# A change to a kernel

A Trainium2 kernel in Tile. Each change is traced through the code before it is run; then its result is given, and at the end why.

## The inputs

From the reference program:

~~~python
D_MODEL = 1024
BATCH = 1
SEQ = 256
DEPTH = 2
MEM_LEN = 256
EPS = 1e-6
D_FF = 2816
CONV_WIDTH = 3
CONV_CH = D_MODEL // 2
SWA_HEADS = 8
SWA_KV_HEADS = 2
SWA_HEAD_DIM = 64
WINDOW = 128
MOBA_HEADS = 8
MOBA_KV_HEADS = 4
MOBA_HEAD_DIM = D_MODEL // MOBA_HEADS
MOBA_BLOCK = 256
MOBA_TOPK = 3
MOBA_Q_CHUNK = 16
REL_BUCKETS = 32
REL_MAX_DIST = 128
REL_HEADS = SWA_HEADS
XA_HEADS = 4
XA_HEAD_DIM = 128
XA_W = XA_HEADS * XA_HEAD_DIM
N_EVEN = (DEPTH + 1) // 2
N_ODD = DEPTH // 2
SWA_Q_W = SWA_HEADS * SWA_HEAD_DIM
SWA_KV_W = SWA_KV_HEADS * SWA_HEAD_DIM
EVEN_IN = 3 * CONV_CH + SWA_Q_W + 2 * SWA_KV_W
EVEN_MIX = CONV_CH + SWA_Q_W
MOBA_Q_W = MOBA_HEADS * MOBA_HEAD_DIM
MOBA_KV_W = MOBA_KV_HEADS * MOBA_HEAD_DIM
ODD_IN = MOBA_Q_W + 2 * MOBA_KV_W
kernel_name = 'hybrid_shortconv_swa_moba_macaron'
_drawn_inputs = setup_inputs
def setup_inputs(seed: int = 0) -> dict:
    key = jax.random.key(seed)
    ks = jax.random.split(key, 32)
    f32 = jnp.float32
    def w(k, shape, fan_in):
        return jax.random.normal(k, shape, f32) * fan_in ** -0.5
    def gain(k, shape):
        return 1.0 + 0.02 * jax.random.normal(k, shape, f32)
    return {
        'x': jax.random.normal(ks[0], (BATCH, SEQ, D_MODEL), f32),
        'mem': jax.random.normal(ks[1], (BATCH, MEM_LEN, D_MODEL), f32),
        'ffn1_norm': gain(ks[2], (DEPTH, D_MODEL)),
        'ffn1_w_gate': w(ks[3], (DEPTH, D_MODEL, D_FF), D_MODEL),
        'ffn1_w_up': w(ks[4], (DEPTH, D_MODEL, D_FF), D_MODEL),
        'ffn1_w_down': w(ks[5], (DEPTH, D_FF, D_MODEL), D_FF),
        'mix_norm': gain(ks[6], (DEPTH, D_MODEL)),
        'ev_w_in': w(ks[7], (N_EVEN, D_MODEL, EVEN_IN), D_MODEL),
        'ev_conv_w': w(ks[8], (N_EVEN, CONV_WIDTH, CONV_CH), CONV_WIDTH),
        'ev_sinks': 0.5 * jax.random.normal(ks[9], (N_EVEN, SWA_HEADS), f32),
        'ev_w_out': w(ks[10], (N_EVEN, EVEN_MIX, D_MODEL), EVEN_MIX),
        'od_w_in': w(ks[11], (N_ODD, D_MODEL, ODD_IN), D_MODEL),
        'od_w_out': w(ks[12], (N_ODD, MOBA_Q_W, D_MODEL), MOBA_Q_W),
        'rel_bias': 0.2 * jax.random.normal(ks[13], (REL_BUCKETS, REL_HEADS), f32),
        'xa_norm': gain(ks[14], (DEPTH, D_MODEL)),
        'xa_w_q': w(ks[15], (DEPTH, D_MODEL, XA_W), D_MODEL),
        'xa_w_kv': w(ks[16], (DEPTH, D_MODEL, 2 * XA_W), D_MODEL),
        'xa_w_o': w(ks[17], (DEPTH, XA_W, D_MODEL), XA_W),
        'mem_norm': gain(ks[18], (D_MODEL,)),
        'ffn2_norm': gain(ks[19], (DEPTH, D_MODEL)),
        'ffn2_w_gate': w(ks[20], (DEPTH, D_MODEL, D_FF), D_MODEL),
        'ffn2_w_up': w(ks[21], (DEPTH, D_MODEL, D_FF), D_MODEL),
        'ffn2_w_down': w(ks[22], (DEPTH, D_FF, D_MODEL), D_FF),
        'final_norm': gain(ks[23], (D_MODEL,)),
    }
def setup_inputs(seed=0):
    import zlib
    import numpy as np
    out = dict(_drawn_inputs(seed))
    spreads = {}
    factors = {'ffn1_norm': 4.157,
     'ev_sinks': 5.402,
     'xa_norm': 8.0,
     'mem_norm': 8.0,
     'ffn2_norm': 6.158,
     'final_norm': 2.901}
    for name, (base, spread) in spreads.items():
        noise = np.random.default_rng([zlib.crc32(name.encode()), seed]).standard_normal(out[name].shape)
        drawn = base * np.exp(spread * noise) if base else spread * noise
        out[name] = __import__('jax').numpy.asarray(drawn.astype(out[name].dtype))
    for name, factor in factors.items():
        out[name] = (out[name] * factor).astype(out[name].dtype)
    return out
~~~

## The kernel

This version passes the check below. Parts that the changes do not touch are left out, as marked.

~~~python
import heapq
import math
from collections import deque
from contextlib import ExitStack
from itertools import chain
import numpy as np
import concourse.bacc as bacc
import concourse.bass as bass
import concourse.tile as tile
from concourse import mybir
from concourse.bass_utils import run_bass_kernel_spmd
from concourse.masks import make_identity
F32 = mybir.dt.float32
F32R = mybir.dt.float32r
AF = mybir.ActivationFunctionType
ALU = mybir.AluOpType
AX = mybir.AxisListType
PSUM = bass.MemoryType.PSUM
DRAM = bass.MemoryType.DRAM
P = 128
D = 1024
KT = D // P
S = 256
FF = 2816
FT = FF // P
DEPTH = 2
EPS = 1e-6
NEG = -1e30
BUCKETS = 32
MAX_DIST = 128
WINDOW = 128
WARM = 8
BLK = 8
CHUNK = 16
SIDE = 4
FIRST = KT * SIDE
STEP = S + SIDE * P
NTILES = 4 * (2 * KT * FT + FT * KT) + KT * 18 + KT * KT + KT * 16 + KT * KT + 2 * (KT * 12 + 4 * KT)
NORMS = ["ffn1_norm", "mix_norm", "xa_norm", "ffn2_norm"]
VCOL = {(n, l): (i * DEPTH + l) * KT for i, n in enumerate(NORMS) for l in range(DEPTH)}
VCOL["mem_norm"] = len(NORMS) * DEPTH * KT
VCOL["conv"] = VCOL["mem_norm"] + KT
VCOL["sinks"] = VCOL["conv"] + 3 * 4
NVEC = VCOL["sinks"] + 8
class Stream:
    AHEAD_BLOCKS = 4
    AHEAD_CHUNKS = 3
    BUFS = 5
    def __init__(self, nc, pool, first, src):
        self.nc, self.pool, self.first, self.src = nc, pool, first, src
        self.order = []
        self.raw, self.split = {}, {}
        self.n_loaded = FIRST // BLK
        self.n_split = 0
        self.due = deque()
        self.n_due = 0
        self.fine = False
        self.part = None
        self.ahead = 2
        self.pin = None
    def _raw(self):
        return self.pool.tile([P, CHUNK * P], F32, name="raw", bufs=4)
    def load_first(self, x, xT):
        rows = []
        for k in range(KT):
            if k % 2 == 0:
                t = self.raw[k // 2] = self._raw()
            o = k % 2 * STEP
            if k % 2 == 0 and k > 0:
                self.nc.sync.dma_start(x[:, k:k + 2], xT[:, k:k + 2])
            cuts = (0, S + P, STEP) if k == 0 else (0, STEP) if k == 1 else (S, STEP)
            for i, j in zip(cuts, cuts[1:]):
                (self.nc.scalar if k == 1 else self.nc.sync).dma_start(t[:, o + i:o + j], self.first[k][:, i:j])
            rows.append(t[:, o:o + S] if k < 2 else x[:, k])
        self.nc.sync.dma_start(x[:, :2], xT[:, :2])
        return rows
    def chunk_of(self, b):
        if b * BLK < FIRST:
            return b, (S, STEP + S)
        c, o = divmod(b * BLK - FIRST, CHUNK)
        return FIRST // BLK + c, (o * P, (o + BLK // 2) * P)
    def _load_to(self, n):
        while self.n_loaded < min(n, FIRST // BLK + (NTILES - FIRST) // CHUNK):
            c = self.n_loaded
            t = self.raw[c] = self._raw()
            self.nc.sync.dma_start(t, self.src[c - FIRST // BLK])
            self.n_loaded += 1
    def _due_to(self, n):
        while self.n_due < min(n, NTILES // BLK):
            self.due.append(self.n_due)
            self.n_due += 1
    def begin(self):
        b = self.due.popleft()
        c, (left, right) = self.chunk_of(b)
        self._load_to(c + 1)
        hi = self.pool.tile([P, BLK * P], F32R, name="whi", bufs=self.BUFS)
        lo = self.pool.tile([P, BLK * P], F32R, name="wlo", bufs=self.BUFS)
        self.split[b] = (hi, lo)
        self.split.pop(b - self.BUFS, None)
        self.n_split = b + 1
        return hi, lo, self.raw[c], left, right
    def piece(self, block, i, j):
        hi, lo, raw, left, right = block
        o = left + i * P if i < BLK // 2 else right + (i - BLK // 2) * P
        src, at = raw[:, o:o + (j - i) * P], slice(i * P, j * P)
        for ins in (self.nc.scalar.activation(hi[:, at], src, AF.Copy),
                    self.nc.vector.tensor_tensor(lo[:, at], src, hi[:, at].bitcast(F32), op=ALU.subtract)):
            if self.pin:
                self.pin(ins)
    def step(self):
        if self.part:
            self.piece(self.part, BLK // 2, BLK)
            self.part = None
        elif self.due:
            self.part = self.begin()
            self.piece(self.part, 0, BLK // 2)
    def fill(self):
        if self.part:
            self.step()
        if not self.due:
            return
        block = self.begin()
        cuts = (0, BLK // 2, BLK) if self.fine else (0, BLK)
        for i, j in zip(cuts, cuts[1:]):
            self.piece(block, i, j)
    def flush(self):
        while self.due or self.part:
            self.fill()
    def take(self, name, layer, row, col, n=1, rows=1):
        i = len(self.order)
        for k in range(n):
            at = k % 2 * P
            self.order.append((name, layer, row, col + k * P, 1) if n == 1 else
                              (name, layer, row, col + 2 * at + k // 2, 2) if rows == 1 else
                              (name, layer, row + at, col + k // 2, 2))
        b, o = divmod(i, BLK)
        assert o + n <= BLK and n in (1, 4)
        self._load_to(self.chunk_of(b)[0] + 1 + self.AHEAD_CHUNKS)
        self._due_to(b + 1 + self.ahead)
        while self.n_split <= b:
            self.fill()
        if self.part and self.n_split == b + 1 and o + n > BLK // 2:
            self.step()
        hi, lo = self.split[b]
        return hi[:, o * P:(o + n) * P], lo[:, o * P:(o + n) * P]
class Order:
    def __init__(self):
        self.t = 0.0
        self.tasks = []
        self.n = 0
        self.kept = False
    def after(self, delay, fn, cost):
        heapq.heappush(self.tasks, (self.t + delay, self.n, fn, cost))
        self.n += 1
    def run(self, fillers):
        fillers = deque(fillers)
        while self.tasks or fillers:
            if self.tasks and self.tasks[0][0] <= self.t:
                self._task()
                continue
            ready = fillers[0][0]() if fillers else math.inf
            if ready <= self.t or (fillers and not self.tasks):
                _, fn, cost = fillers.popleft()
                self.t = max(self.t, ready if ready < math.inf else self.t)
                self.t += cost
                fn()
            elif self.tasks and self.tasks[0][0] <= ready:
                self.t = self.tasks[0][0]
                self._task()
            else:
                self.t = ready
    def _task(self):
        _, _, fn, cost = heapq.heappop(self.tasks)
        self.t += cost
        fn()
def always():
    return 0.0
def paired(t):
    return t.rearrange("p (b a) -> p a b", b=2)
def halves(t):
    return t.rearrange("p (b a) -> p b a", b=2)
def unpaired(ps):
    return ps.rearrange("p (a b) -> p b a", b=2)
class Split:
    def __init__(self, t):
        v = t.rearrange("p (b m a) -> p b m a", b=2, m=2)
        self.v, self.hi, self.lo = v, v[:, :, 0], v[:, :, 1]
        self.both = paired(t)
        self.high, self.low = self.both[:, :P], self.both[:, P:]
def build(nc, tc, ctx, a):
    consts = ctx.enter_context(tc.tile_pool(name="consts", bufs=1))
    wpool = ctx.enter_context(tc.tile_pool(name="wpool", bufs=1))
    act = ctx.enter_context(tc.tile_pool(name="act", bufs=1))
    psum = ctx.enter_context(tc.tile_pool(name="psum", bufs=1, space=PSUM))
    dram = ctx.enter_context(tc.tile_pool(name="dram", bufs=1, space=DRAM))
    def acc_tile():
        return psum.tile([P, 512], F32, name="acc", bufs=4)
    def sc_tile():
        return psum.tile([P, 512], F32, name="sc", bufs=2)
    def tr_tile():
        return psum.tile([P, 512], F32, name="tr", bufs=2)
    def w1():
        return act.tile([P, S], F32, name="w1", bufs=8)
    def w2():
        return act.tile([P, 512], F32, name="w2", bufs=6)
    def p2():
        return act.tile([P, 512], F32R, name="p2", bufs=4)
    x = consts.tile([P, KT, S], F32, name="x")
    vecs = consts.tile([P, NVEC], F32, name="vecs")
    warm = consts.tile([P, P], F32, name="warm")
    nc.vector.memset(warm, 0.0)
    ws = Stream(nc, wpool, a["w0"], a["w"])
# ... lines 213 to 215 left out
    ident = consts.tile([P, P], F32, name="ident")
    make_identity(nc, ident)
    ones = consts.tile([P, 1], F32, name="ones")
    nc.gpsimd.memset(ones, 1.0)
    mhalf = consts.tile([P, 2], F32, name="mhalf")
    nc.gpsimd.memset(mhalf, -0.5)
    nc.scalar.activation(act.tile([P, 2], F32, name="ms", bufs=2), warm[:, :2], AF.Silu)
    pt = tr_tile()
    for _ in range(WARM):
        nc.tensor.matmul(pt[:, :P], warm, warm, start=True, stop=True)
    pe = Order()
    def col(key, k):
        c = VCOL[key] + k
        return vecs[:, c:c + 1]
    class Normed:
        pass
    def new_normed(key, name, n_bufs, keep=False):
        n = Normed()
        n.key = key
        n.x = [None] * KT
        n.name, n.n_bufs = name, n_bufs
        n.acc = None
        n.ready = False
        n.waiting = []
        n.keep = keep
        return n
    def normed_tile(n, k, src, stream=None):
        g = col(n.key, k)
        n.x[k] = x2 = Split(act.tile([P, 2 * S], F32R, name=n.name, bufs=n.n_bufs))
        nc.scalar.activation(x2.hi, halves(src), AF.Copy, scale=g)
        nc.vector.scalar_tensor_tensor(x2.lo, halves(src), g, x2.hi.bitcast(F32), op0=ALU.mult, op1=ALU.subtract)
        if stream is not None:
            squares(n, k, stream)
    def keep(ins):
        return tc.keep_in_program_order(ins) if pe.kept else ins
    def squares(n, k, stream, pairs=KT - 2):
        if k < pairs:
            if k % 2 == 0:
                return
            sq = w2()
            keep(nc.scalar.activation(sq, stream[:, k - 1:k + 1].rearrange("p k s -> p (k s)"), AF.Square))
            if k == 1:
                n.acc = sq
            else:
                keep(nc.vector.tensor_tensor(n.acc, n.acc, sq, op=ALU.add))
            if k == pairs - 1:
                two, n.acc = n.acc, act.tile([P, S], F32, name="sqacc", bufs=2)
                keep(nc.vector.tensor_tensor(n.acc, two[:, :S], two[:, S:], op=ALU.add))
        else:
            sq = act.tile([P, S], F32, name="sq", bufs=1)
            nc.scalar.activation(sq, stream[:, k], AF.Square)
            nc.vector.tensor_tensor(n.acc, n.acc, sq, op=ALU.add)
    def norm_scale(n, delay=2300, unpin=False, wide=True, turn=True):
        def sums():
            pt = tr_tile()
            ms = act.tile([P, 2], F32, name="ms", bufs=2)
            for t in range(2):
                part = n.acc[:, t * P:(t + 1) * P]
                if turn:
                    nc.tensor.transpose(pt[:, t * P:(t + 1) * P], part, ident)
                else:
                    keep(nc.tensor.matmul(pt[:, t:t + 1], part, ones, start=True, stop=True))
            if turn:
                nc.vector.tensor_reduce(ms, halves(pt[:, :S]), axis=AX.X, op=ALU.add)
            keep(nc.vector.tensor_scalar(ms, ms if turn else pt[:, :2], 1.0 / D, EPS, op0=ALU.mult, op1=ALU.add))
            n.rcol = act.tile([P, 2], F32, name="rcolm" if n.keep else "rcol", bufs=1 if n.keep else 2)
            nc.gpsimd.tensor_tensor(n.rcol, ms, mhalf, op=ALU.pow)
            pe.after(*((2900 if pe.kept else 2200, spread, 120) if wide else (1400, known, 0)))
        def spread():
            pt = tr_tile()
            for t in range(2):
                keep(nc.tensor.transpose(pt[:, t * P:(t + 1) * P], n.rcol[:, t:t + 1].to_broadcast([P, P]), ident))
            n.rbc = act.tile([P, S], F32, name="rbcm" if n.keep else "rbc", bufs=1 if n.keep else 2)
            keep(nc.scalar.activation(n.rbc, pt[:, :S], AF.Copy))
            known()
        def known():
            n.ready = True
            ws.fine = False
            if unpin:
                ws.pin = None
            if pe.kept:
                pe.kept, ws.ahead = False, ws.AHEAD_BLOCKS
            for fn in n.waiting:
                fn()
            n.waiting = []
        pe.after(delay, sums, 250)
    def when_scaled(n, fn):
        if n.ready:
            fn()
        else:
            n.waiting.append(fn)
    def mm(ps, w, x2, start, stop):
        keep(nc.tensor.matmul(ps, w[0], x2.both, start=start, stop=False))
        keep(nc.tensor.matmul(ps[:, :S], w[1], x2.high, start=False, stop=stop))
    def mm_narrow(ps, w, x2, start, stop):
        nc.tensor.matmul(ps[:, :S], w[0], x2.high, start=start, stop=False)
        nc.tensor.matmul(ps[:, :S], w[0], x2.low, start=False, stop=False)
        nc.tensor.matmul(ps[:, :S], w[1], x2.high, start=False, stop=stop)
    def join(out, ps):
        keep(nc.scalar.activation(halves(out), unpaired(ps[:, S:]), AF.Copy))
        keep(nc.vector.tensor_tensor(halves(out), unpaired(ps[:, :S]), halves(out), op=ALU.add))
        return out
    def group(name, layer, c, n, evac, scaled=True):
        cell = []
        def part(ks):
            def go():
                if ks[0] == 0:
                    cell.append(acc_tile())
                ps = cell[0]
                for k in ks:
                    mm_narrow(ps, ws.take(name, layer, k * P, c), n.x[k], k == 0, k == KT - 1)
                if ks[-1] == KT - 1:
                    src = unpaired(ps[:, :S])
                    if not scaled:
                        evac(src)
                        return
                    if not n.ready:
                        src = halves(w1())
                        nc.scalar.activation(src, unpaired(ps[:, :S]), AF.Copy)
                    when_scaled(n, lambda: evac(src))
            return always, go, len(ks) * 327
        return [part(range(4)), part(range(4, 8))]
    def group_tok(name, layer, c, n, evac):
        ps = []
        def part(ks):
            def go():
                if ks[0] == 0:
                    ps.extend(acc_tile() for _ in range(2))
                for k in ks:
                    wh, wl = (paired(w) for w in ws.take(name, layer, k * P, c, 4))
                    for t in range(2):
                        xh, xl = (n.x[k].v[:, t, h] for h in range(2))
                        nc.tensor.matmul(ps[t], xh, wh, start=k == 0, stop=False)
                        nc.tensor.matmul(ps[t], xh, wl, start=False, stop=False)
                        nc.tensor.matmul(ps[t], xl, wh, start=False, stop=k == KT - 1)
                if ks[-1] == KT - 1:
                    when_scaled(n, lambda: evac(ps))
            return always, go, len(ks) * 1300
        return [part(range(k, k + 2)) for k in range(0, KT, 2)]
    def add_to_x(j, part, nxt):
        nc.vector.tensor_tensor(halves(x[:, j]), part, halves(x[:, j]), op=ALU.add)
        normed_tile(nxt, j, x[:, j], x)
    def split_into(x2, src):
        nc.scalar.activation(x2.hi, src, AF.Copy)
        nc.vector.tensor_tensor(x2.lo, src, x2.hi.bitcast(F32), op=ALU.subtract)
        return x2
    def h_tile():
        return Split(act.tile([P, 2 * S], F32R, name="h", bufs=FT))
    def split_tile(src):
        return split_into(h_tile(), src)
    def split_all(parts):
        for hi, _, src in parts:
            nc.scalar.activation(hi, src, AF.Copy)
        for hi, lo, src in parts:
            nc.vector.tensor_tensor(lo, src, hi.bitcast(F32), op=ALU.subtract)
    def to_tokens(out):
        tok = dram.tile([S, D], F32, name="tok")
        to = tok.rearrange("(c i) (k p j) -> p k i c j", i=32, p=4, j=32)
        for k in range(0, KT, 2):
            t = act.tile([P, 2 * S], F32, name="q2", bufs=2)
            tc.keep_in_program_order(nc.vector.transpose(t, x[:, k:k + 2].rearrange("p k s -> p (k s)")))
            for p in range(4):
                for i in range(2):
                    tc.keep_in_program_order(nc.gpsimd.dma_start(
                        to[p, k + i], t[32 * p:32 * p + 32, i * S:(i + 1) * S].rearrange("i (c j) -> i c j", j=32)))
        nc.gpsimd.dma_start(out, tok.rearrange("(u q) f -> q u f", u=2))
    def ffn(which, layer, n, nxt, first=False, last=False):
        h = [None] * FT
        cur = {}
        def gates():
            for f in range(SIDE):
                cur[f, 0] = (acc_tile if f < SIDE // 2 else sc_tile)()
            for k in range(KT):
                for f in range(SIDE):
                    w = ws.take(f"{which}_w_gate", layer, k * P, f * P)
                    mm(cur[f, 0], w, n.x[k], k == 0, k == KT - 1)
            pe.kept, ws.pin = True, tc.keep_in_program_order
            ws.fill()
            for k in range(4):
                squares(n, k, x, KT)
            ws.fill()
            for f in range(SIDE):
                cur[f, 0] = join(w1(), cur[f, 0])
            ws.fill()
            for k in range(4, KT):
                squares(n, k, x, KT)
        def gate_up(f, part, ks):
            def go():
                if ks[0] == 0:
                    cur[f, part] = acc_tile()
                ps = cur[f, part]
                w = f"{which}_w_{'up' if part else 'gate'}"
                for k in ks:
                    mm(ps, ws.take(w, layer, k * P, f * P), n.x[k], k == 0, k == KT - 1)
                if ks[-1] == KT - 1:
                    if pe.kept:
                        ws.flush()
                    cur[f, part] = join(w1(), ps)
                    if part == 1:
                        when_scaled(n, lambda: evac(f, cur[f, 0], cur[f, 1]))
                    if not n.ready:
                        ws.flush()
            return always, go, len(ks) * 327
        def evac(f, g, u):
            nc.vector.tensor_tensor(g, g, n.rbc, op=ALU.mult)
            nc.scalar.activation(g, g, AF.Silu)
            ws.fill()
            nc.vector.tensor_tensor(u, g, u, op=ALU.mult)
            ws.fill()
            h[f] = split_tile(halves(u))
            ws.flush()
        def down(j):
            def go():
                ps = acc_tile()
                ws.fine = j == KT - 1
                for k in range(FT):
                    w = ws.take(f"{which}_w_down", layer, k * P, j * P)
                    (mm_narrow if ws.fine else mm)(ps, w, h[k], k == 0, k == FT - 1)
                t = w1()
                part = unpaired(ps[:, :S]) if ws.fine else halves(join(t, ps))
                nc.vector.scalar_tensor_tensor(halves(t), part, 0.5, halves(n.rbc), op0=ALU.mult, op1=ALU.mult)
                add_to_x(j, halves(t), nxt)
                ws.flush()
            return always, go, FT * 327
        def down_tok():
            late = 2 * (ws.BUFS - 1)
            half_r = act.tile([P, 2], F32, name="half_r", bufs=1)
            pe.after(30000, lambda: nc.vector.tensor_scalar(half_r, n.rcol, 0.5, None, op0=ALU.mult), 0)
            pss, got, mean = {}, {}, [EPS, EPS]
            def part(fs, *regions):
                c = regions[0][1] // 512
                def go():
                    for f in fs:
                        if (f, c) not in got:
                            got[f, c] = ws.take(f"{which}_w_down", layer, f * P, c * 512, 4)
                        for reg in regions:
                            u, c0, c1 = reg
                            if f == 0:
                                pss[reg] = (sc_tile if c == 1 and c1 - c0 == 512 else acc_tile)()[:, :c1 - c0]
                            ps = pss[reg]
                            wh, wl = (paired(w)[:, (c0 - c * 512) // 2:(c1 - c * 512) // 2] for w in got[f, c])
                            hh, hl = (h[f].v[:, u, m] for m in range(2))
                            nc.tensor.matmul(ps, hh, wh, start=f == 0, stop=False)
                            nc.tensor.matmul(ps, hh, wl, start=False, stop=False)
                            nc.tensor.matmul(ps, hl, wh, start=False, stop=f == FT - 1)
                    if fs[-1] == FT - 1:
                        for u, c0, c1 in regions:
                            evac_tok(u, slice(c0, c1), pss[u, c0, c1])
                return always, go, sum(len(fs) * (c1 - c0) * 654 // 512 for _, c0, c1 in regions)
            def evac_tok(u, at, ps):
                y = xtok[:, u, at]
                nc.vector.scalar_tensor_tensor(y, ps, half_r[:, u:u + 1], y, op0=ALU.mult, op1=ALU.add)
                ms = act.tile([P, 1], F32, name="mean", bufs=4)
                junk = w2()[:, :at.stop - at.start]
                nc.vector.tensor_tensor_reduce(junk, y, y, 1.0 / D, mean[u], ALU.mult, ALU.add, ms)
                mean[u] = ms
                if at.stop < D:
                    nc.gpsimd.tensor_tensor(y, y, gfin[:, at], op=ALU.mult)
                    return
                r = act.tile([P, 1], F32, name="rcol", bufs=2)
                nc.gpsimd.tensor_tensor(r, ms, mhalf[:, 0:1], op=ALU.pow)
                nc.vector.tensor_tensor(y, y, gfin[:, at], op=ALU.mult)
                out = a["out"][u * P:(u + 1) * P]
                cuts = (0, 384, 704, D)
                nc.scalar.activation(xtok[:, u, :cuts[1]], xtok[:, u, :cuts[1]], AF.Copy, scale=r)
                nc.scalar.dma_start(out[:, :cuts[1]], xtok[:, u, :cuts[1]])
                for i, j in zip(cuts[1:], cuts[2:]):
                    nc.vector.tensor_scalar(xtok[:, u, i:j], xtok[:, u, i:j], r, None, op0=ALU.mult)
                    nc.sync.dma_start(out[:, i:j], xtok[:, u, i:j])
            end = range(FT - late, FT)
            right = ((0, 512, D), (1, 512, 768), (1, 768, D))
            return [part(range(i, i + 2), (0, 0, 512), (1, 0, 512)) for i in range(0, FT, 2)] + [
                part(range(FT - late), *right)] + [part(end, reg) for reg in right]
        norm_scale(n, 17300 if first else 2300, unpin=True, turn=not first)
        parts = (range(4), range(4, KT))
        ups = [(always, gates, FIRST * 327)] if first else []
        ups += [gate_up(f, part, ks) for f in range(FT) for part in range(2) for ks in parts
                if not (first and part == 0 and f < SIDE)]
        if last:
            xtok = act.tile([P, 2, D], F32, name="bias", bufs=1)
            gfin = act.tile([P, D], F32, name="kT", bufs=1)
            src = a["final_norm"]
            nc.sync.dma_start(gfin, bass.AP(tensor=src.tensor, offset=src.offset, ap=[[0, P], [1, D]]))
            when_scaled(n, lambda: pe.after(6000, lambda: to_tokens(xtok), 0))
        pe.run(ups + (down_tok() if last else [down(j) for j in range(KT)]))
    def small(name):
        return act.tile([P, 2], F32, name=name, bufs=4)
    def normalize(pr, spans, den):
        inv = small("inv")
        nc.vector.reciprocal(inv, den)
        for t, (a0, a1) in enumerate(spans):
            nc.scalar.activation(pr[:, a0:a1], pr[:, a0:a1], AF.Copy, scale=inv[:, t:t + 1])
    CAUSAL = ((0, P), (P, 3 * P))
    FULL = ((0, S), (S, 2 * S))
    def softmax(pss, bias, sink):
        pr = w2()
        neg, den = small("neg"), small("den")
        for t, (a0, a1) in enumerate(CAUSAL):
            view = halves if len(pss[t].shape) == 3 else lambda v: v
            b = bias[:, :] if t else bias[:, P:]
            nc.vector.tensor_tensor_reduce(view(pr[:, a0:a1]), pss[t], view(b), -1.0,
                                           -NEG if sink is None else sink[1], ALU.add, ALU.min, neg[:, t:t + 1])
        for t, (a0, a1) in enumerate(CAUSAL):
            nc.scalar.activation(pr[:, a0:a1], pr[:, a0:a1], AF.Exp, bias=neg[:, t:t + 1], scale=-1.0,
                                 accum_out=den[:, t:t + 1])
        if sink is not None:
            es = small("es")
            nc.scalar.activation(es, neg, AF.Exp, bias=sink[0])
            ws.fill()
            nc.vector.tensor_tensor(den, den, es, op=ALU.add)
        else:
            ws.fill()
        normalize(pr, CAUSAL, den)
        return pr
    def q2_tile():
        return Split(act.tile([P, 2 * S], F32R, name="q2", bufs=2))
    def attend_all(n, q2, k2, v2, values, done):
        state = {}
        def go_scores():
            ps = state["ps"] = sc_tile()
            for t in range(2):
                out = ps[:, t * S:(t + 1) * S]
                qh, ql = (q2.v[:, t, m] for m in range(2))
                nc.tensor.matmul(out, qh, k2.high, start=True, stop=False)
                nc.tensor.matmul(out, qh, k2.low, start=False, stop=False)
                nc.tensor.matmul(out, ql, k2.high, start=False, stop=True)
            when_scaled(n, soft)
        def soft():
            ps, pr = state["ps"], w2()
            neg, den = small("neg"), small("den")
            nc.vector.tensor_reduce(neg, ps.rearrange("p (t k) -> p t k", t=2), axis=AX.X, op=ALU.max, negate=True)
            nc.vector.tensor_tensor(neg, neg, n.rs, op=ALU.mult)
            for t, (a0, a1) in enumerate(FULL):
                nc.scalar.activation(halves(pr[:, a0:a1]), unpaired(ps[:, a0:a1]), AF.Exp, bias=neg[:, t:t + 1],
                                     scale=n.rs[:, t:t + 1], accum_out=den[:, t:t + 1])
            ws.step()
            inv = small("inv")
            for t, (a0, a1) in enumerate(FULL):
                r = inv[:, t:t + 1]
                nc.vector.reciprocal(r, den[:, t:t + 1])
                if t == 0:
                    nc.vector.tensor_scalar(pr[:, a0:a1], pr[:, a0:a1], r, None, op0=ALU.mult)
                else:
                    nc.scalar.activation(pr[:, a0:a1], pr[:, a0:a1], AF.Copy, scale=r)
            ws.step()
            state["p"] = pr
            pe.after(4300, go_turn, 450)
        def go_turn():
            if len(turned) > 1:
                pe.after(500, go_turn, 0)
                return
            turned.append(True)
            pt, pr = tr_tile(), state["p"]
            for t in range(2):
                for u in range(2):
                    at = (2 * t + u) * P
                    nc.tensor.transpose(pt[:, at:at + P], pr[:, t * S + u * P:t * S + (u + 1) * P], ident)
            hi, lo = p2(), p2()
            nc.scalar.activation(hi, pt, AF.Copy)
            nc.vector.tensor_tensor(lo, pt, hi.bitcast(F32), op=ALU.subtract)
            ws.step()
            state["pT"] = [m.rearrange("p (b u a) -> p u a b", b=2, u=2) for m in (hi, lo)]
            pe.after(2200, go_weigh, 680)
        def go_weigh():
            if values() > pe.t:
                pe.after(min(values() - pe.t, 1300), go_weigh, 0)
                return
            turned.pop()
            out = tr_tile()[:, :S]
            hi, lo = state["pT"]
            for u in range(2):
                vh, vl = v2(u)
                ins = nc.tensor.matmul(out, vh, hi[:, u], start=u == 0, stop=False)
                if u == 0:
                    tc.keep_in_program_order(ins)
                nc.tensor.matmul(out, vh, lo[:, u], start=False, stop=False)
                nc.tensor.matmul(out, vl, hi[:, u], start=False, stop=u == 1)
            done(split_tile(unpaired(out)))
            ws.step()
        pe.after(1000, go_scores, 680)
    turned = []
    def weigh_two(prs, v2, store, delay):
        state = {}
        def go_turn():
            if turned:
                pe.after(400, go_turn, 0)
                return
            turned.append(True)
            first, last = tr_tile(), tr_tile()
            for s, pr in enumerate(prs):
                for to, at in ((0, 0), (1, 1)):
                    nc.tensor.transpose(first[:, s * S + to * P:s * S + (to + 1) * P], pr[:, at * P:(at + 1) * P], ident)
            for s, pr in enumerate(prs):
                nc.tensor.transpose(last[:, s * P:(s + 1) * P], pr[:, 2 * P:3 * P], ident)
            hi, lo, end = p2(), p2(), p2()
            nc.scalar.activation(hi, first, AF.Copy)
            nc.vector.tensor_tensor(lo, first, hi.bitcast(F32), op=ALU.subtract)
            end = Split(end)
            nc.scalar.activation(end.hi, halves(last[:, :S]), AF.Copy)
            nc.vector.tensor_tensor(end.lo, halves(last[:, :S]), end.hi.bitcast(F32), op=ALU.subtract)
            state["pT"] = (paired(hi), paired(lo)), (end.high, end.low)
            pe.after(1600, go_weigh, 1000)
        def go_weigh():
            turned.clear()
            out = tr_tile()
            for t, (ph, pl) in enumerate(state["pT"]):
                ps = out if t == 0 else out[:, S:]
                vh, vl = v2(t)
                nc.tensor.matmul(ps, vh, ph, start=t == 0, stop=False)
                nc.tensor.matmul(ps, vh, pl, start=False, stop=False)
                nc.tensor.matmul(ps, vl, ph, start=False, stop=t == 1)
            store(out.rearrange("p (q s) -> p s q", s=2))
            ws.flush()
        pe.after(delay, go_turn, 700)
    def attend_causal(q, k2, bias, prs):
        def go_scores():
            q2 = split_into(q2_tile(), halves(q))
            ps = sc_tile()
            for t, (out, kh, kl) in enumerate(((ps[:, :P], k2.hi[:, 0], k2.lo[:, 0]), (ps[:, P:3 * P], k2.high, k2.low))):
                qh, ql = (q2.v[:, t, m] for m in range(2))
                nc.tensor.matmul(out, qh, kh, start=True, stop=False)
                nc.tensor.matmul(out, qh, kl, start=False, stop=False)
                nc.tensor.matmul(out, ql, kh, start=False, stop=True)
            prs.append(softmax([ps[:, :P], unpaired(ps[:, P:3 * P])], bias, None))
        pe.after(1400, go_scores, 680)
    def attend_two(q, k2, v2, biases, sinks, done):
        state = {}
        def go_scores():
            q2 = split_into(q2_tile(), halves(q))
            both = [sc_tile(), sc_tile()]
            for t in range(2):
                ps = both[t][:, :(t + 1) * S]
                kh, kl = (paired(k)[:, :(t + 1) * P] for k in k2)
                qh, ql = (q2.v[:, t, m] for m in range(2))
                nc.tensor.matmul(ps, qh, kh, start=True, stop=False)
                nc.tensor.matmul(ps, qh, kl, start=False, stop=False)
                nc.tensor.matmul(ps, ql, kh, start=False, stop=True)
            state["p"] = [softmax([ps[:, :(t + 1) * S].rearrange("p (k s) -> p s k", s=2)[:, s] for t, ps in enumerate(both)],
                                  biases[s], sinks[s]) for s in range(2)]
            weigh_two(state["p"], v2, store, 5600)
        def store(out):
            x2 = h_tile()
            parts = [(slice(64 * s, 64 * s + 64), out[64 * s:64 * s + 64, s]) for s in range(2)]
            split_all([(x2.hi[r], x2.lo[r], halves(src)) for r, src in parts])
            done(x2)
        pe.after(1400, go_scores, 1000)
    def out_proj(name, layer, o, nxt, early):
        n_k = len(o)
        fillers = []
        for js, cuts in ((range(0, 4), (0, *early, n_k)), (range(4, 8), (0, n_k))):
            ps = {}
            for part, j in [(range(*cut), j) for cut in zip(cuts, cuts[1:]) for j in js]:
                def ready(part=part):
                    got = [o[k] for k in part]
                    return math.inf if any(g is None for g in got) else max(g[1] for g in got)
                def go(j=j, part=part, ps=ps):
                    if part[0] == 0:
                        ps[j] = acc_tile()
                    for k in part:
                        mm_narrow(ps[j], ws.take(name, layer, k * P, j * P), o[k][0], k == 0, k == n_k - 1)
                    if part[-1] == n_k - 1:
                        add_to_x(j, unpaired(ps[j][:, :S]), nxt)
                        ws.flush()
                fillers.append((ready, go, len(part) * 327))
        return fillers
    line = dram.tile([2, 8, 384], F32, name="line")
    dists = dram.tile([2, P, 8, 384], F32, name="dists")
    def make_bias(behind):
        t = act.tile([8, 768 + BUCKETS + 1], F32, name="kT", bufs=1)
        by, tab = t[:, :768], t[:, 768:]
# ... lines 686 to 699 left out
    def load_bias(which):
        t = act.tile([P, 8, 256], F32, name="bias", bufs=1)
        nc.gpsimd.dma_start(t, bass.AP(tensor=dists.tensor, offset=dists.offset + which * P * 8 * 384 + 127,
                                       ap=[[8 * 384 - 1, P], [384, 8], [1, 256]]))
        return t
    made = {}
    def k_groups(name, layer, c, n, k2):
        def evac(h):
            def fn(t):
                k = w1()
                nc.vector.tensor_tensor(halves(k), t, halves(n.rbc), op=ALU.mult)
                split_into(k2[h], halves(k))
            return fn
        return [f for h in range(4) for f in group(name, layer, c + h * P, n, evac(h))]
    def v_group(name, layer, c, n, vh, vl):
        def evac(pss):
            for t, ps in enumerate(pss):
                r = n.rcol[:, t:t + 1]
                nc.scalar.activation(vh[:, t], ps, AF.Copy, scale=r)
                nc.vector.scalar_tensor_tensor(vl[:, t], ps, r, vh[:, t].bitcast(F32), op0=ALU.mult, op1=ALU.subtract)
        return group_tok(name, layer, c, n, evac)
    def mem_v_group(layer, half, vh, vl):
        at = slice(half * S, (half + 1) * S)
        ps = []
        def evac(t):
            r = mn.rcol[:, t:t + 1]
            nc.scalar.activation(vh[:, t, at], ps[t], AF.Copy, scale=r)
            nc.vector.scalar_tensor_tensor(vl[:, t, at], ps[t], r, vh[:, t, at].bitcast(F32), op0=ALU.mult, op1=ALU.subtract)
        def part(k0):
            def go():
                if k0 == 0:
                    ps.extend(acc_tile()[:, :S] for _ in range(2))
                w = [[paired(w) for w in ws.take("xa_w_kv", layer, k * P, 512 + half * S, 4, 2)] for k in (k0, k0 + 2)]
                for t in range(2):
                    for k in range(k0, k0 + 4):
                        xh, xl = (mn.x[k].v[:, t, m] for m in range(2))
                        wh, wl = (w[:, k % 2 * P:(k % 2 + 1) * P] for w in w[(k - k0) // 2])
                        nc.tensor.matmul(ps[t], xh, wh, start=k == 0, stop=False)
                        nc.tensor.matmul(ps[t], xh, wl, start=False, stop=False)
                        nc.tensor.matmul(ps[t], xl, wh, start=False, stop=k == KT - 1)
                    if k0 + 4 == KT:
                        evac(t)
                if k0 + 4 == KT:
                    made[layer, half] = pe.t + 1300
            return always, go, 8 * 3 * 112
        return [part(0), part(4)]
    def collector(o, i):
        def done(t):
            o[i] = (t, pe.t + 900)
        return done
    def kv2_tiles():
        k = act.tile([P, 4 * S], F32R, name="kT", bufs=1)
        for s in range(4):
            r = slice(64 * (1 - s % 2), 64 * (1 - s % 2) + 64)
            nc.gpsimd.memset(k[r, s * S:(s + 1) * S].bitcast(F32), 0.0)
        v = act.tile([P, 2 * S], F32R, name="v", bufs=1)
        return (k[:, :2 * S], k[:, 2 * S:]), (v[:, :S], v[:, S:])
    def even_mixer(n, nxt, bias, sinks, kv2, extra):
        k2, v2 = kv2
        o = [None] * 8
        def evac_k(t):
            kT = w1()
            nc.vector.tensor_tensor(halves(kT), t, halves(n.rbc), op=ALU.mult)
            for s in range(2):
                r, at = slice(64 * s, 64 * s + 64), slice(s * S, (s + 1) * S)
                nc.scalar.activation(k2[0][r, at], kT[r], AF.Copy)
                nc.vector.tensor_tensor(k2[1][r, at], kT[r], k2[0][r, at].bitcast(F32), op=ALU.subtract)
        def evac_v(t):
            vT = w1()
            nc.vector.tensor_tensor(halves(vT), t, halves(n.rbc), op=ALU.mult)
            def go():
                pt = tr_tile()
                for i in range(2):
                    nc.tensor.transpose(pt[:, i * P:(i + 1) * P], vT[:, i * P:(i + 1) * P], ident)
                nc.scalar.activation(v2[0], pt[:, :S], AF.Copy)
                nc.vector.tensor_tensor(v2[1], pt[:, :S], v2[0].bitcast(F32), op=ALU.subtract)
            pe.after(800, go, 150)
        def evac_q(i):
            def fn(t):
                q = w1()
                nc.vector.scalar_tensor_tensor(halves(q), t, 64 ** -0.5, halves(n.rbc), op0=ALU.mult, op1=ALU.mult)
                attend_two(q, k2, lambda t: [v[:, t * P:(t + 1) * P] for v in v2], [bias[:, i], bias[:, i + 4]],
                           [[t[:, h:h + 1] for t in sinks] for h in (i, i + 4)], collector(o, 4 + i))
            return fn
        conv = {}
        def evac_c(c):
            def fn(t):
                conv[c] = act.tile([P, S], F32, name="cg", bufs=1)
                nc.scalar.activation(halves(conv[c]), t, AF.Copy)
            return fn
        def square_scale():
            n.rsq = act.tile([P, S], F32, name="sq", bufs=1)
            nc.scalar.activation(n.rsq, n.rbc, AF.Square)
        def evac_u(c):
            def fn(t):
                u = w1()
                nc.vector.tensor_tensor(halves(u), t, halves(n.rsq), op=ALU.mult)
                cv = act.tile([P, S + 2], F32, name="cv", bufs=2)
                nc.gpsimd.memset(cv[:, :2], 0.0)
                nc.gpsimd.tensor_tensor(cv[:, 2:], u, conv[c], op=ALU.mult)
                conv[c] = cv
            return fn
        def evac_b(c):
            def fn(t):
                cv = conv[c]
                taps = [col("conv", j * 4 + c) for j in range(3)]
                b = w1()
                nc.vector.tensor_tensor(halves(b), t, halves(n.rbc), op=ALU.mult)
                y = w1()
                nc.scalar.activation(y, cv[:, :S], AF.Copy, scale=taps[0])
                nc.vector.scalar_tensor_tensor(y, cv[:, 1:S + 1], taps[1], y, op0=ALU.mult, op1=ALU.add)
                nc.vector.scalar_tensor_tensor(y, cv[:, 2:S + 2], taps[2], y, op0=ALU.mult, op1=ALU.add)
                nc.vector.tensor_tensor(y, y, b, op=ALU.mult)
                collector(o, c)(split_tile(halves(y)))
                ws.flush()
            return fn
        W = "ev_w_in"
# ... lines 817 to 825 left out
    def odd_mixer(n, nxt, bias, extra):
        k2 = [h_tile() for _ in range(4)]
        vh, vl = (act.tile([P, 2, 512], F32R, name=name, bufs=1) for name in ("kT", "v"))
        o = [None] * 8
        prs = [[] for _ in range(4)]
        def evac_q(h):
            c, s = divmod(h, 2)
            def store(out):
                tiles = [h_tile() for _ in range(2)]
                split_all([(t.hi, t.lo, halves(out[:, i])) for i, t in enumerate(tiles)])
                for i, t in enumerate(tiles):
                    collector(o, 2 * c + i)(t)
            def fn(t):
                q = w1()
                nc.vector.scalar_tensor_tensor(halves(q), t, 128 ** -0.5, halves(n.rbc), op0=ALU.mult, op1=ALU.mult)
                attend_causal(q, k2[c], bias[:, h], prs[c])
                if s == 1:
                    weigh_two(prs[c], lambda t: [v[:, t, c * P:(c + 1) * P] for v in (vh, vl)], store, 6600)
            return fn
        W = "od_w_in"
# ... lines 846 to 850 left out
    def memory(layer, n, nxt, k2):
        o = [None] * 4
        v2 = act.tile([P, 2, 2, 512], F32R, name="bias", bufs=1)
        def scale():
            n.rs = small("rs")
            nc.vector.tensor_scalar(n.rs, n.rcol, 128 ** -0.5, None, op0=ALU.mult)
        def evac_q(h):
            def fn(t):
                at = slice(h * P, (h + 1) * P)
                attend_all(n, split_into(q2_tile(), t), k2[h], lambda u: (v2[:, 0, u, at], v2[:, 1, u, at]),
                           lambda: made.get((layer, h // 2), math.inf), collector(o, h))
                ws.step()
            return fn
        when_scaled(n, scale)
        norm_scale(n, wide=False)
        ws.pin = tc.keep_in_program_order
# ... lines 867 to 882 left out
    nsinks = consts.tile([P, 8], F32, name="nsinks")
    def biases():
        nc.vector.tensor_scalar(nsinks, vecs[:, VCOL["sinks"]:VCOL["sinks"] + 8], -1.0, None, op0=ALU.mult)
        make_bias(n.rbc)
        early["bias"] = load_bias(0)
    mn = new_normed("mem_norm", "h", FT, keep=True)
    def load_mem():
        mem = wpool.tile([P, KT, S], F32, name="raw", bufs=4)
        nc.sync.dma_start(mem, a["memT"])
        return mem
    def mem_scale():
        mem = load_mem()
        for k in range(KT):
            squares(mn, k, mem)
        norm_scale(mn, 30000)
# ... lines 898 to 901 left out
    def mem_keys(layer):
        k2 = act.tile([P, 4, 2 * S], F32R, name="k2", bufs=1)
        keys[layer] = [Split(k2[:, h]) for h in range(4)]
        pe.after(9000, lambda: [normed_tile(mn, k, m[:, k]) for m in [load_mem()] for k in range(KT)], 0)
        return k_groups("xa_w_kv", layer, 0, mn, keys[layer])
# ... lines 907 to 923 left out
def runs():
    n = 255 - np.arange(S)
    exact = BUCKETS // 2
    nf = np.maximum(n, 1).astype(np.float32)
    large = exact + (np.log(nf / np.float32(exact)) / np.float32(math.log(MAX_DIST / exact))
                     * np.float32(BUCKETS - exact)).astype(np.int32)
    bucket = np.where(n < exact, n, np.minimum(large, BUCKETS - 1))
    cuts = [0] + [i for i in range(1, S) if bucket[i] != bucket[i - 1]] + [S]
    return [(BUCKETS - 1 - int(bucket[i]), i, j) for i, j in zip(cuts, cuts[1:])]
def tokens_last(m):
    return np.ascontiguousarray(m.reshape(S, KT, P).transpose(2, 1, 0))
def kernel(**inputs):
# ... lines 936 to 939 left out
    a = {k: nc.dram_tensor(f"in_{k}", s, F32, kind="ExternalInput").ap() for k, s in shapes.items()}
    a["out"] = nc.dram_tensor("out", (S, D), F32, kind="ExternalOutput").ap()
# ... lines 942 to 950 left out
    first = np.empty((KT, P, STEP), inp["x"].dtype)
# ... lines 952 to 978 left out
~~~

## The check

Each version is built for the chip and then run in the instruction-level simulator with its race detector on. The run must end, and the outputs must be finite and agree with the reference within bounds. A version can fail by a data race, a semaphore race, a deadlock, NaN or inf, wrong values, a read of memory that it has not written, or a refusal by the build. The simulator fills memory that was never written with NaN and refuses most reads of bytes that still belong to an earlier tile. Tile gives a tile its slot at its first write; tiles of one tag take their slots in the order in which the code first writes them, while other ready work may be reordered; a deadlock over slots is found when the kernel is built.

## Change 1, to the kernel above

~~~diff
--- before.py
+++ after.py
@@ -291,12 +291,11 @@
         def known():
             n.ready = True
             ws.fine = False
-            if unpin:
+            if unpin and not pe.kept:
                 ws.pin = None
-            if pe.kept:
-                pe.kept, ws.ahead = False, ws.AHEAD_BLOCKS
-            for fn in n.waiting:
-                fn()
+            n.pending = len(n.waiting)
+            for i, fn in enumerate(n.waiting):
+                pe.after(i * 2620, fn, 0) if pe.kept else fn()
             n.waiting = []
         pe.after(delay, sums, 250)
     def when_scaled(n, fn):
@@ -396,6 +395,7 @@
             ws.fill()
             for f in range(SIDE):
                 cur[f, 0] = join(w1(), cur[f, 0])
+            ws._due_to(FIRST // BLK + 3)
             ws.fill()
             for k in range(4, KT):
                 squares(n, k, x, KT)
@@ -412,11 +412,16 @@
                         ws.flush()
                     cur[f, part] = join(w1(), ps)
                     if part == 1:
+                        if n.ready and pe.kept:
+                            n.pending += 1
                         when_scaled(n, lambda: evac(f, cur[f, 0], cur[f, 1]))
                     if not n.ready:
                         ws.flush()
             return always, go, len(ks) * 327
         def evac(f, g, u):
+            if pe.kept:
+                evac_steps(f, g, u)
+                return
             nc.vector.tensor_tensor(g, g, n.rbc, op=ALU.mult)
             nc.scalar.activation(g, g, AF.Silu)
             ws.fill()
@@ -424,6 +429,22 @@
             ws.fill()
             h[f] = split_tile(halves(u))
             ws.flush()
+        def evac_steps(f, g, u):
+            def gate():
+                keep(nc.vector.tensor_tensor(g, g, n.rbc, op=ALU.mult))
+                keep(nc.scalar.activation(g, g, AF.Silu))
+                pe.after(1300, high, 0)
+            def high():
+                keep(nc.vector.tensor_tensor(u, g, u, op=ALU.mult))
+                h[f] = h_tile()
+                keep(nc.scalar.activation(h[f].hi, halves(u), AF.Copy))
+                pe.after(1300, low, 0)
+            def low():
+                keep(nc.vector.tensor_tensor(h[f].lo, halves(u), h[f].hi.bitcast(F32), op=ALU.subtract))
+                n.pending -= 1
+                if not n.pending:
+                    pe.kept, ws.pin, ws.ahead = False, None, ws.AHEAD_BLOCKS
+            gate()
         def down(j):
             def go():
                 ps = acc_tile()
~~~

### Trace

1. Hunks in order.
- `known()`: `ws.pin` is no longer cleared while `pe.kept`. The reset of `pe.kept` and `ws.ahead` leaves. Waiters are queued as tasks 2620 apart while kept. `n.pending` is new.
- `gates()`: `ws._due_to(FIRST // BLK + 3)` is added before the third `ws.fill()`. It touches tags `whi`, `wlo`, `raw`.
- `gate_up`: `n.pending += 1` for an up projection finished while ready and kept.
- `evac`: goes to `evac_steps` while kept.
- `evac_steps`: three tasks, `gate`, `high`, `low`, over g and u (tag `w1`, 8 slots) and `h[f]` (tag `h`, 22 slots), all through `keep`. The last `low` clears kept.

2. Does the extra block in `gates()` overrun a ring? FIRST = 8*4 = 32, BLK = 8, so `_due_to(7)`. The last take in `gates` is i = 31, b = 3: `_due_to(3+1+2)` made 6 blocks due, and `n_split` is 4. The three fills now split blocks 4, 5 and 6; earlier the third found nothing due. Block 6 is the seventh `whi` tile and reuses the slot of block 1, whose matmuls were written earlier in `gates`. Its source is `divmod(48-32, 16)` = (1, 0), so chunk 5. `_load_to(3+1+3)` has written the loads of chunks 0 to 6. The bytes have a writer, and the reused slot's readers all precede. This closes.

3. Is `n.pending` defined before `gate_up` adds to it? The guard is `n.ready and pe.kept`, and `known()` sets `n.pending` in the same call as `n.ready`. It closes. Whether some left-out line registers another waiter on this norm, which would be counted but never subtracted, cannot be told: the caller is left out.

4. Now the order in which code is written, from `Order.run`. `norm_scale(n, 17300, ...)` queues `sums` at 17300. A filler adds its cost to `pe.t`, then emits.
- `gates`: 32*327, t = 10464.
- f=0 up: 11772, 13080. f=1 up: 14388, 15696. f=2 up: 17004, then 18312 (17300 was not yet due at 17004).
- `sums`: t = 18562, `spread` queued at 18562 + 2900 = 21462.
- f=3 up: 19870, 21178.
- f=4 gate, first half (k 0..3): t = 22486, since 21462 was not due at 21178.
- `spread`: t = 22606, and `known()` runs inside it with four waiters, f = 0..3, from the printed ffn lines.

5. What does `known()` emit now? `pe.kept` is True since `gates`, so the four evacuations are queued at 22606, 25226, 27846 and 30466. The first is due at once: `evac_steps(0, ...)` calls `gate()`, which writes `g *= n.rbc` and Silu, and queues `high` at 22606 + 1300 = 23906. Earlier, all four `evac` bodies were written here, before any further `w1()`.

6. Which item is emitted next? At t = 22606 the head task is at 23906, not due. The filler, f=4 gate second half, is popped: t = 23914, and `go` runs before the task heap is looked at again. So the join of f=4 is written before `high` of f=0.

7. How many `w1` tiles are live there? `join(w1(), ...)` in `gates` made g0, g1, g2, g3; the up projections made u0, u1, u2, u3. That is 8 of `bufs=8`. The join of f=4's gate asks for the ninth. Every g still has its `u = g*u` to come, in `high`, and every u still has `high` and `low` to come. No slot can be released before a `high`. The first that could be free is g0's, after `high` of f=0: `keep(nc.vector.tensor_tensor(u, g, u, op=ALU.mult))`.

8. Could the scheduler move `high` of f=0 ahead of the join? Other ready work may be reordered, but these are held. `pe.kept` is still True, so `join` holds both its instructions:
- ACT: `keep(nc.scalar.activation(halves(out), ...))`, the first write of g4, which needs a slot.
- DVE: `keep(nc.vector.tensor_tensor(halves(out), ...))`, which reads that write.
Then comes the held DVE multiply of `high` for f=0. On DVE the join's add stands before the multiply. The add waits for the ACT copy; the copy waits for a `w1` slot; the slot waits for the multiply, which is behind the add. That is a closed cycle on slots and held order. The Trainium skill's page "VectorE: DVE Perf Modes" gives no reordering that would open it; its sibling "TensorE: Matmul & The Clock Gate" says ACT and DVE queues are strict FIFO.

9. Is the estimate sensitive to other tasks? The margin is only 8 (23906 against 23914), but the loop compares with t before the filler's cost, 22606. Any `high` 1300 after its `gate` is passed by a 1308 filler started at the same t. A task of substantial cost from unseen lines could shift this, but even then the second ninth-or-later tile follows: f=4's up join, two fillers on, needs a tenth slot. By that time g1 is still held, because f=1's gate comes at 25226 and its `high` near 26526. u0 is freed only by `low` at about 25214, if it is written in time. So the supply stays thin, with several chances for the same cycle.

10. Remaining places. PSUM: f=4's `acc` tile stays held until its join, so the stall spreads there but has no separate fault. `h_tile()` in `high` is first written by the held ACT copy, and `low` writes the other half before any `down`. `ws.ahead` stays 2 longer, which changes prefetch only. Operands of `evac_steps` are SBUF F32/F32R on ACT and DVE, the same forms as in `evac` and `split_into`, with in-place g and u at identical addresses. No space is added.

11. Weighing. The ring extension in `gates` closes. The staggered evacuation does not: eight `w1` tiles await tasks not yet written, while a held join for the ninth is written before them. The cycle is found when slots are given out, before any data is computed, so it would precede any wrong value. The leftover doubt lies in unseen tasks on `pe` and in exactly how strictly the hold orders the DVE add. The forecast is a deadlock over the `w1` slots, met at build.

Verdict before the run: it deadlocks (chance of passing: 6 in 100).

### Result

The version deadlocked.

~~~text
DeadlockException: Deadlock detected!
Tile cv_2844 (needed by I-2845, InstMemset from kernel.py::819) is waiting for a slot of tag 'cv' (without tag= or offset=, a tile's tag is its name) of pool 'act' (bufs=2); all of that tag's slots are held by cv_2626, cv_2738.
Tile raw_541 (needed by I-542, InstDMACopy from kernel.py::86) is waiting for a slot of tag 'raw' (without tag= or offset=, a tile's tag is its name) of pool 'wpool' (bufs=4); all of that tag's slots are held by raw_276, raw_322, raw_379, raw_444.
Tile w1_408 (needed by I-409, InstActivation from kernel.py::314) is waiting for a slot of tag 'w1' (without tag= or offset=, a tile's tag is its name) of pool 'act' (bufs=8); all of that tag's slots are held by w1_251, w1_254, w1_257, w1_260, w1_294, w1_318, w1_344, w1_375.
If the tiles on a line above must be live at the same time, raise bufs= for their tag or give some of them another tag.
  line 963, in kernel: with tile.TileContext(nc, schedule_with_timeline_sim=True) as tc, ExitStack() as ctx:
~~~

## Trying a fix

Steps 7 and 8 found it: w1_408, wanted by I-409 at line 314, is g4; holders w1_251 to w1_260 are g0 to g3, w1_294 to w1_375 are u0 to u3. The repair tried here writes `high` of f=0 before that join.

~~~diff
--- before.py
+++ after.py
@@ -434,5 +434,5 @@
                 keep(nc.vector.tensor_tensor(g, g, n.rbc, op=ALU.mult))
                 keep(nc.scalar.activation(g, g, AF.Silu))
-                pe.after(1300, high, 0)
+                pe.after(1300 if f else 0, high, 0)
             def high():
                 keep(nc.vector.tensor_tensor(u, g, u, op=ALU.mult))
~~~

`high` of f=0 becomes due at 22606, so g0 frees before the g4 join. Its `low`, due at 23906, frees u0 before the u4 join at 26530. Both `high` tasks due at 27830, for f=4 and f=1, precede the g5 join at 29146, and later joins find slots. No space is added. The risk is left-out tasks falling in the longer held window, whose costs or held instructions could close another cycle; the printed timing favours a pass. Chance of passing: 77 in 100.

The patched version passed the check.

The pass confirms that `high` of f=0, made due at once, frees g0 for the held join. This cures the fault for the check; the patched version was not run on a chip. The patch gives up the 1300 pause before that one `high`, and the rest of the stagger stays. The order still rests on modelled costs. A ninth `w1` slot would be another place to mend, if SBUF has room; no run tried it.

## Why change 1 failed

A tile gets its slot at its first write, and the instructions of step 8 passed to `keep` hold their written order on their engine while `pe.kept`. Therefore neither the last reader of a reused slot nor anything it waits for may be held behind the instruction that needs that slot, or behind one that waits for that instruction. The rule rests on the check's terms and on `keep`. Before the change, `known()` cleared `pe.kept` and then wrote all waiting `evac` bodies before the f=4 join.

On a chip. The build stops while the instructions are being ordered, so no program exists and nothing reaches a chip.

The trace in hindsight. Steps 6 to 8 decided it and hold. The failing build and the pass with one delay changed settle step 11's doubt about unseen tasks and about how strictly the hold works. Step 9 is false in "its `high` near 26526": at 25222 the task due at 25226 is not ready, so a filler runs to 26530, `gate` of f=1 is written then, and its `high` is due at 27830. "needs a tenth slot" in the same step is false too: once `high` of f=0 is written before the g4 join, `low` frees u0 before the u4 join, and u4 is the eighth live tile. The verdict rests on neither. Step 3 left open whether left-out lines add a waiter; step 4 counted only the printed waiters and tasks.

To carry over. When an evacuation is broken into delayed tasks while program order is held, replay the task clock and count the live tiles of each tag at every new tile. Where the last reader of the slot being reused, or anything it waits for, would be held behind the instruction that needs the slot or behind one that waits for that instruction, write the reader first.
